# A change to a kernel

A Trainium2 kernel in Tile for eight cores. Each change is traced through the code before it is run; then its result is given, and at the end why.

## The inputs

From the reference program:

~~~python
D_MODEL = 1024
BATCH = 1
SEQ = 1024
DEPTH = 2
GRID_W = 64
CTX_LEN = 256
N_MIXERS = 4
ATT_HEADS = 8
ATT_DK = 64
ATT_DV = 2 * ATT_DK
ATT_QK_WIDTH = ATT_HEADS * 2 * ATT_DK
ATT_WIDTH = ATT_HEADS * ATT_DV
Q_BLOCK = 128
ROPE_BASE = 10000.0
CONF_WIDTH = D_MODEL
CONF_KW = 31
SC_WIDTH = D_MODEL
SC_KW = 3
POOL_WIDTH = D_MODEL
POOL_WINDOWS = (2, 4, 8, 16)
POOL_GROUP = POOL_WIDTH // len(POOL_WINDOWS)
DEEPNORM_ALPHA = (2 * DEPTH) ** 0.25
DEEPNORM_BETA = (8 * DEPTH) ** -0.25
LN_EPS = 1e-5
kernel_name = "hybrid_interleaved_diffusion_block"
_drawn_inputs = setup_float32
def setup_float32(seed: int = 0) -> dict:
    key = jax.random.key(0)
    ks = iter(jax.random.split(key, 64))
    nrm = lambda shape, s: jax.random.normal(next(ks), shape, jnp.float32) * s
    nA, nB, nC, nD = (_layers_of_kind(k) for k in range(N_MIXERS))
    D = D_MODEL
    return {
        "x": nrm((BATCH, SEQ, D), 1.0),
        "c": nrm((BATCH, D), 1.0),
        "ctx": nrm((BATCH, CTX_LEN, D), 1.0),
        "c_ctx": nrm((D,), 1.0),
        "mod_w": nrm((DEPTH, D, 3 * D), D ** -0.5),
        "mod_b": nrm((DEPTH, 3 * D), 0.02),
        "ln_g": 1.0 + nrm((DEPTH, D), 0.05),
        "ln_b": nrm((DEPTH, D), 0.02),
        "attn_w_in": nrm((nA, D, 2 * ATT_QK_WIDTH + 2 * ATT_WIDTH), D ** -0.5),
        "attn_w_out": nrm((nA, ATT_WIDTH, D), ATT_WIDTH ** -0.5 * DEEPNORM_BETA),
        "attn_lambda_q1": nrm((nA, ATT_DK), 0.1),
        "attn_lambda_k1": nrm((nA, ATT_DK), 0.1),
        "attn_lambda_q2": nrm((nA, ATT_DK), 0.1),
        "attn_lambda_k2": nrm((nA, ATT_DK), 0.1),
        "attn_subln_g": 1.0 + nrm((nA, ATT_DV), 0.05),
        "conf_w_in": nrm((nB, D, 3 * CONF_WIDTH), D ** -0.5),
        "conf_dw_w": nrm((nB, CONF_KW, CONF_WIDTH), CONF_KW ** -0.5),
        "conf_dw_b": nrm((nB, CONF_WIDTH), 0.02),
        "conf_ln_g": 1.0 + nrm((nB, CONF_WIDTH), 0.05),
        "conf_ln_b": nrm((nB, CONF_WIDTH), 0.02),
        "conf_w_out": nrm((nB, CONF_WIDTH, D), CONF_WIDTH ** -0.5 * DEEPNORM_BETA),
        "sc_w_in": nrm((nC, D, 4 * SC_WIDTH), D ** -0.5),
        "sc_conv_w": nrm((nC, SC_KW, SC_WIDTH), SC_KW ** -0.5),
        "sc_w_out": nrm((nC, SC_WIDTH, D), SC_WIDTH ** -0.5 * DEEPNORM_BETA),
        "pool_w_in": nrm((nD, D, 2 * POOL_WIDTH), D ** -0.5),
        "pool_w_group": nrm((nD, len(POOL_WINDOWS), POOL_GROUP, POOL_GROUP), POOL_GROUP ** -0.5),
        "pool_scale": 1.0 + nrm((nD, POOL_WIDTH), 0.1),
        "pool_w_out": nrm((nD, POOL_WIDTH, D), POOL_WIDTH ** -0.5 * DEEPNORM_BETA),
    }
def setup_float32(seed=0):
    import zlib
    import numpy as np
    out = dict(_drawn_inputs(seed))
    spreads = {}
    factors = {'mod_b': 5.643,
     'attn_lambda_q1': 200.0,
     'attn_lambda_q2': 45.952,
     'attn_lambda_k2': 23.464,
     'attn_subln_g': 8.0,
     'conf_dw_b': 8.0,
     'conf_ln_g': 8.0,
     'conf_ln_b': 29.984}
    for name, (base, spread) in spreads.items():
        noise = np.random.default_rng([zlib.crc32(name.encode()), seed]).standard_normal(out[name].shape)
        drawn = base * np.exp(spread * noise) if base else spread * noise
        out[name] = __import__('jax').numpy.asarray(drawn.astype(out[name].dtype))
    for name, factor in factors.items():
        out[name] = (out[name] * factor).astype(out[name].dtype)
    return out
def setup_inputs():
    return {k: jnp.asarray(v).astype(jnp.bfloat16) for k, v in setup_float32(0).items()}
~~~

## The kernel

This version passes the check below. Parts that the changes do not touch are left out, as marked.

~~~python
import math
import numpy as np
import ml_dtypes
import concourse.bass as bass
from concourse import mybir
from concourse.masks import make_identity
from concourse.libnrt import logical_to_physical_core_id, get_dma_mask_from_physical
BF = mybir.dt.bfloat16
F32 = mybir.dt.float32
AF = mybir.ActivationFunctionType
OP = mybir.AluOpType
AX = mybir.AxisListType
G = [list(range(8))]
W8 = ("core_a", "core_b", "hbm")
ALPHA = math.sqrt(2.0)
EPS = 1e-5
LR_LO, LR_HI = math.exp(-60.0), math.exp(60.0)
NSUM = 2048
def input_shard_spec():
    return {
        "x": (None, W8, None),
        "ctx": (None, W8, None),
        "c": (None, W8),
        "c_ctx": (W8,),
        "mod_w": (None, W8, None),
        "conf_dw_w": (None, None, W8),
        "conf_dw_b": (None, W8),
    }
def _consts():
# ... lines 30 to 34 left out
    ang = np.concatenate([ar, ar, ac, ac], -1).astype(np.float32)
    cos = np.concatenate([np.cos(ang).T] * 2, 0)
    sin = np.concatenate([np.sin(ang).T] * 2, 0)
    rm = np.zeros((128, 128), np.float32)
# ... lines 39 to 50 left out
    cb = np.concatenate([rm, e4, msk, sel], 1).astype(bf)
    return cb, cos.astype(bf), sin.astype(bf)
def kernel(tc, ins, outs):
    nc = tc.nc
# ... lines 55 to 60 left out
    with tc.sbuf_pool(name="sb", bufs=1) as sb, tc.sbuf_pool(name="wk", bufs=2) as wk, \
            tc.psum_pool(name="ps", bufs=1) as pp, \
            tc.manual_schedule(engines={mybir.EngineType.PE, mybir.EngineType.DVE, mybir.EngineType.Activation}):
        def S(shape, dt, name, tag=None):
            return sb.tile(shape, dt, name=name, tag=tag or name)
        def big():
            return pp.tile([128, 1024], F32, name="big", tag="big", bufs=2)
        def av(name):
            return pp.tile([128, 512], F32, name=name, tag="av", bufs=3)
        pre = [True]
        def misc(shape, dt):
            if pre[0]:
                return pp.tile(shape, dt, name="avm", tag="av", bufs=3)
            return pp.tile(shape, dt, name="misc", tag="misc", bufs=1)
# ... lines 75 to 87 left out
        ld(out=co[:], in_=ins["ctx"][0])
        ld(out=mbr[:], in_=ins["mod_b"].rearrange("l (i p) -> (l i) p", p=128))
        wact = S([1, 1], F32, "wact")
        nc.scalar.activation(wact[:], warm[0:1, 0:1], AF.Tanh)
        ident_t = S([128, 128], BF, "ident")
        make_identity(nc, ident_t[:])
        ident = ident_t[:]
        onesb_t = S([128, 128], BF, "onesb")
        onesf_t = S([128, 128], F32, "onesf")
        nc.gpsimd.memset(onesb_t[:], 1.0)
        nc.gpsimd.memset(onesf_t[:], 1.0)
        onesb, onesf = onesb_t[:], onesf_t[:]
        def fill(n):
            fp_ = pp.tile([128, 512], F32, name="fill", tag="misc", bufs=1)
            for _ in range(n):
                nc.tensor.matmul(fp_[:], lhsT=warm[:, 0:128], rhs=warm[:], start=True, stop=True)
        fill(5)
        def fill_big(n):
            fp_ = big()
            for _ in range(n):
                nc.tensor.matmul(fp_[:, 0:512], lhsT=warm[:, 0:128], rhs=warm[:], start=True, stop=True)
        wi = ins["attn_w_in"][0].rearrange("(k p) n -> p k n", p=128)
        wvz = S([128, 8, 256], BF, "wvz")
        wa = [S([128, 8, 128], BF, f"wa{j}") for j in range(2)]
        ld(out=wa[0][:], in_=wi[:, :, bass.ds(pid * 128, 128)])
        rm = cb[:, 0:128]
        e4 = cb[:, 128:160]
        msk = cb[0:32, 160:164]
        sel = cb[0:32, 164:172]
        mm = nc.tensor.matmul
        negh = S([128, 1], F32, "negh")
        nc.gpsimd.memset(negh[:], -0.5)
        inv = S([128, 1], BF, "inv")
        nc.gpsimd.memset(inv[:], 1.0 / 1024)
        def tr(o, i, idn):
            mm(o, lhsT=i, rhs=idn, start=True, stop=True, is_transpose=True)
        xT = S([128, 8, 128], BF, "xT")
        cxT = S([128, 8, 32], BF, "cxT")
        def xtr(j):
            tps = pp.tile([128, 2, 128], BF, name="tps", tag="av", bufs=3)
            for i in range(2):
                k = 2 * j + i
                tr(tps[:, i, :], xo[:, 128 * k:128 * k + 128], ident)
            nc.vector.tensor_copy(xT[:, 2 * j:2 * j + 2, :], tps[:])
        xtr(0)
        cth = S([128, 2], F32, "cth")
        nc.scalar.activation(cth[:], ccol[:], AF.Tanh, scale=0.5)
        chf = S([128, 2], F32, "chf")
        csl = S([128, 2], BF, "csl")
        nc.vector.tensor_scalar_mul(chf[:], ccol[:], 0.5)
        nc.vector.scalar_tensor_tensor(csl[:], cth[:], 1.0, chf[:], op0=OP.add, op1=OP.mult)
        xal = S([128, 4, 8, 2, 128], BF, "xal", "xal")
        xall = [xal[:, j] for j in range(4)]
        cal = S([128, 8, 8, 32], BF, "cal")
        def modpart(n, mw, mps, w):
            for i in range(n):
                last = mm(mps[:, i * w:i * w + w], lhsT=mw[:, 128 * i:128 * i + 128], rhs=csl[:, 0:w], start=(i == 0), stop=True,
                          skip_group_check=True)
            return last
        xtr(1)
        xtr(2)
        xtr(3)
        fill(1)
        mps0 = misc([128, 32], F32)
        colev = modpart(16, mw0, mps0, 2)
        col0 = S([128, 32], F32, "mcol0")
        nc.vector.tensor_copy(col0[:], mps0[:])
        cps_ = pp.tile([128, 8, 32], BF, name="ctps", tag="av", bufs=3)
        for k in range(8):
            tr(cps_[:, k, :], co[:, 128 * k:128 * k + 128], ident[0:32, 0:32])
        nc.vector.tensor_copy(cxT[:], cps_[:])
        mbp = misc([128, 48], BF)
        tr(mbp[:], mbr[:], ident[0:48, 0:48])
        mbc = S([128, 48], F32, "mbc")
        nc.vector.tensor_copy(mbc[:], mbp[:])
        for l in range(2):
            nc.vector.tensor_scalar_add(mbc[:, 24 * l + 8:24 * l + 16], mbc[:, 24 * l + 8:24 * l + 16], 1.0)
        fill(4)
        mcp0 = S([128, 8, 32], F32, "mcp0")
        with tc.collective(replica_groups=G, shared_outs=[xal[:], cal[:], mcp0[:]], sems=6) as cc:
            def agx(j):
                return cc.remote_dma_broadcast_einops(xall[j], xT[:, 2 * j:2 * j + 2, :], remote_sem=cc.sems[j],
                                                      repeat="R p k f -> S p R k f")
            n0 = agx(0)
            nr = cc.remote_dma_broadcast_einops(mcp0[:], col0[:], remote_sem=cc.sems[4], repeat="R p f -> S p R f")
            n1, n2, n3 = agx(1), agx(2), agx(3)
            n4 = cc.remote_dma_broadcast_einops(cal[:], cxT[:], remote_sem=cc.sems[5], repeat="R p k f -> S p R k f")
            cc.wait_inc(cc.sems[0], n0, acquire=[xall[0]])
            fence0 = cc.wait_inc(cc.sems[4], nr, acquire=[mcp0[:]])
            cc.wait_inc(cc.sems[1], n1, acquire=[xall[1]])
            cc.wait_inc(cc.sems[2], n2, acquire=[xall[2]])
            cc.wait_inc(cc.sems[3], n3, acquire=[xall[3]])
            fence1 = cc.wait_inc(cc.sems[5], n4, acquire=[cal[:]])
        def after(inst, fence):
            tc.add_manual_dep(inst.ins, fence.ins.name, mybir.DependencyInfo(mybir.DependencyClass.Sync, mybir.DependencyReason.DATA))
        def ldl(fence, **kw):
            after(nc.sync.dma_start(**kw), fence)
        ldl(colev, out=wa[1][:], in_=wi[:, :, bass.ds(pid * 128 + 1024, 128)])
        cos = S([128, 1024], BF, "cos")
        sin = S([128, 1024], BF, "sin")
        mwg = S([128, 1024], BF, "mwg", "mw")
        lq = S([64, 4], BF, "lq")
        sg = S([128, 1], BF, "sg")
        ldl(fence0, out=cb[:], in_=d_cb[:])
        ldl(fence0, out=cos[:], in_=d_cos[:])
        ldl(fence0, out=sin[:], in_=d_sin[:])
        ldl(fence0, out=wvz[:, :, 0:128], in_=wi[:, :, bass.ds(pid * 128 + 2048, 128)])
        ldl(fence0, out=mwg[:], in_=ins["mod_w"][0, :, 2048:3072])
        ldl(fence0, out=wvz[:, :, 128:256], in_=wi[:, :, bass.ds(pid * 128 + 3072, 128)])
        for j, n in enumerate(["attn_lambda_q1", "attn_lambda_k1", "attn_lambda_q2", "attn_lambda_k2"]):
            ldl(fence0, out=lq[:, j:j + 1], in_=ins[n].rearrange("o p -> p o"))
        ldl(fence0, out=sg[:], in_=ins["attn_subln_g"].rearrange("o p -> p o"))
        W = {}
        wc = []
        rowb = []
        def modsum(dst, src, bias):
            nc.vector.tensor_reduce(dst, src, axis=AX.X, op=OP.add)
            nc.vector.tensor_add(dst, dst, bias)
        def misc1(shape, dt):
            return pp.tile(shape, dt, name="misc", tag="misc", bufs=1)
        def gate_diag(l, g):
            gc = S([128, 8], F32, f"gatec{l}")
            nc.vector.tensor_scalar_mul(gc[:], g, 1.0 / ALPHA)
            gd = S([128, 8, 128], BF, f"gated{l}", "gated")
            for k in range(8):
                nc.vector.tensor_scalar_mul(gd[:, k, :], ident, gc[:, k:k + 1])
            W["gd", l] = gd
            W["gr", l] = S([128, 1024], BF, f"gater{l}", "gater")
        def gate_mm(l, h):
            ps = misc1([128, 512], F32)
            mm(ps[:], lhsT=onesb, rhs=W["gd", l][:, 4 * h:4 * h + 4, :].rearrange("p a b -> p (a b)"), start=True, stop=True)
            W["gps", l, h] = ps
        def gate_ev(l, h):
            nc.vector.tensor_copy(W["gr", l][:, 512 * h:512 * h + 512], W["gps", l, h][:])
        mc0 = S([128, 16, 2], F32, "mc0")
        modsum(mc0[:], mcp0[:].rearrange("p r (i w) -> p i w r", w=2), mbc[:, 0:16].unsqueeze(2).to_broadcast([128, 16, 2]))
        hx = [S([128, 1024], BF, f"hx{k}") for k in range(8)]
        hc = [S([128, 256], BF, f"hc{k}") for k in range(8)]
        qT = S([128, 1024], BF, "qT")
        kT = S([128, 1280], BF, "kT")
        qk0 = [big(), big()]
        qk1 = [av("qps1"), av("kps1")]
        def mod_x(k):
            xa = xall[k // 2]
            nc.vector.tensor_scalar(hx[k][:].rearrange("p (r f) -> p r f", r=8), xa[:, :, k % 2, 0:128],
                                    mc0[:, 8 + k, 0:1], mc0[:, k, 0:1], op0=OP.mult, op1=OP.add)
        def mod_c(k):
            nc.scalar.activation(hc[k][:].rearrange("p (r f) -> p r f", r=8), cal[:, :, k, :], AF.Identity,
                                 scale=mc0[:, 8 + k, 1:2], bias=mc0[:, k, 1:2])
        def proj(dst, w, h, kk):
            for k in kk:
                mm(dst[:, 0:512], lhsT=wa[w][:, k, :], rhs=hx[k][:, 512 * h:512 * h + 512], start=(k == 0), stop=(k == 7))
        qb = {}
        def evac(which, h):
            t = wk.tile([128, 512], BF, name="qb", bufs=4)
            src = (qk0, qk1)[h][which]
            nc.scalar.copy(t[:], src[:, 0:512])
            t1 = wk.tile([128, 512], BF, name="t1", bufs=4)
            (nc.vector if h == 0 else nc.gpsimd).tensor_tensor(out=t1[:], in0=t[:], in1=cos[:, 512 * h:512 * h + 512], op=OP.mult)
            qb[which, h] = t, t1
        def rope_mm(which, h, ps):
            mm(ps, lhsT=rm, rhs=qb[which, h][0][:], start=True, stop=True)
            qb[which, h] += (ps, wk.tile([128, 512], BF, name="t2"))
        def rope_sin(which, h):
            _, t1, ps, t2 = qb[which, h]
            nc.vector.tensor_mul(t2[:], ps, sin[:, 512 * h:512 * h + 512])
        def rope_add(which, h):
            _, t1, ps, t2 = qb[which, h]
            nc.vector.tensor_add((qT, kT)[which][:, 512 * h:512 * h + 512], t1[:], t2[:])
        for j in range(3):
            for k in (2 * j, 2 * j + 1):
                mod_x(k)
            for k in (2 * j, 2 * j + 1):
                proj(qk0[0], 0, 0, (k,))
                proj(qk1[0], 0, 1, (k,))
            for k in (2 * j, 2 * j + 1):
                proj(qk0[1], 1, 0, (k,))
                proj(qk1[1], 1, 1, (k,))
        for k in (6, 7):
            mod_x(k)
        for k in range(8):
            mod_c(k)
        kk = (6, 7)
        proj(qk0[0], 0, 0, kk)
        proj(qk0[1], 1, 0, kk)
        evac(0, 0)
        evac(1, 0)
        proj(qk1[1], 1, 1, kk)
        rope_mm(0, 0, qk0[0][:, 512:1024])
        proj(qk1[0], 0, 1, kk)
        evac(1, 1)
        evac(0, 1)
        rope_mm(1, 0, qk0[1][:, 512:1024])
        rope_sin(0, 0)
        rope_sin(1, 0)
        rope_add(0, 0)
        rope_add(1, 0)
        vts = [S([128, 129], BF, f"vt{t}") for t in range(10)]
        for t in range(10):
            nc.gpsimd.memset(vts[t][:, 128:129], 1.0)
        gz = S([128, 8, 128], F32, "gz")
        def pv(t, ps=None):
            ps = ps or misc1([128, 128], F32)[:]
            for k in range(8):
                mm(ps, lhsT=hx[k][:, 128 * t:128 * t + 128], rhs=wvz[:, k, 0:128], start=(k == 0), stop=(k == 7))
            nc.vector.tensor_copy(vts[t][:, 0:128], ps)
        def pz_mm(t, ps):
            for i in range(2):
                for k in range(8):
                    mm(ps[:, i, :], lhsT=hx[k][:, 128 * (t + i):128 * (t + i) + 128], rhs=wvz[:, k, 128:256],
                       start=(k == 0), stop=(k == 7))
        def pz_th(ps):
            th = wk.tile([128, 2, 128], F32, name="thz", bufs=2)
            nc.scalar.activation(th[:], ps, AF.Tanh, scale=0.5)
            return th
        def pz_gz(t, ps, th):
            nc.vector.scalar_tensor_tensor(gz[:, t:t + 2, :], th[:], 1.0, ps, op0=OP.add, op1=OP.mult)
        def pz(t):
            ps = misc1([128, 2, 128], F32)
            pz_mm(t, ps)
            pz_gz(t, ps[:], pz_th(ps[:]))
        def vctx():
            ps = misc1([128, 256], F32)
            for i in range(2):
                for k in range(8):
                    mm(ps[:, 128 * i:128 * i + 128], lhsT=hc[k][:, 128 * i:128 * i + 128], rhs=wvz[:, k, 0:128],
                       start=(k == 0), stop=(k == 7))
            for i in range(2):
                nc.vector.tensor_copy(vts[8 + i][:, 0:128], ps[:, 128 * i:128 * i + 128])
        def rsqrt_(dst, var, eps):
            n = dst.shape[1]
            ve = wk.tile([128, 4], F32, name="ve")
            nc.vector.tensor_scalar_add(ve[:, 0:n], var, eps)
            nc.gpsimd.tensor_tensor(out=dst, in0=ve[:, 0:n], in1=negh[:].to_broadcast([128, n]), op=OP.pow)
        def fold_sg():
            sgc = S([128, 1], F32, "sgc")
            nc.vector.tensor_scalar_mul(sgc[:], sg[:], 0.4)
            nc.vector.tensor_scalar_mul(W["gr", 0][:], W["gr", 0][:], sgc[:])
        def prep_lambda():
            lpf = S([64, 2], F32, "lpf")
            nc.vector.tensor_mul(lpf[:, 0:1], lq[:, 0:1], lq[:, 1:2])
            nc.vector.tensor_mul(lpf[:, 1:2], lq[:, 2:3], lq[:, 3:4])
            lps = misc1([128, 2], F32)
            mm(lps[:], lhsT=onesf[0:64, :], rhs=lpf[:], start=True, stop=True)
            le = S([128, 2], F32, "le")
            lsb = S([128, 2], F32, "lsb")
            nc.vector.tensor_copy(lsb[:], lps[:])
            nc.scalar.activation(le[:], lsb[:], AF.Exp)
            nlam = S([128, 1], F32, "nlam")
            nc.vector.scalar_tensor_tensor(nlam[:], le[:, 1:2], -0.2, le[:, 0:1], op0=OP.add, op1=OP.subtract)
            W["nlam"] = nlam
        def prep_vec():
            vps = misc1([128, 33], BF)
            tr(vps[:], vrow[:], ident[0:33, 0:33])
            vcol = S([128, 33], F32, "vcol")
            nc.vector.tensor_copy(vcol[:], vps[:])
            W["vcol"] = vcol
        def prep_mod1():
            mc1 = S([128, 24], F32, "mc1")
            modsum(mc1[:], mcp1[:].rearrange("p r i -> p i r"), mbc[:, 24:48])
            vcol = W["vcol"]
            acol = S([128, 8], F32, "acol")
            bcol = S([128, 8], F32, "bcol")
            nc.vector.tensor_mul(acol[:], vcol[:, 16:24], mc1[:, 8:16])
            nc.vector.tensor_mul(bcol[:], vcol[:, 24:32], mc1[:, 8:16])
            nc.vector.tensor_add(bcol[:], bcol[:], mc1[:, 0:8])
            W["acol"], W["bcol"] = acol, bcol
            gate_diag(1, mc1[:, 16:24])
        def prep_conv():
            wrep = S([32, 4, 4, 32], BF, "wrep")
            nc.vector.tensor_tensor(out=wrep[:], in0=wcr[:].rearrange("p (g c) -> p g c", g=4).unsqueeze(2).to_broadcast([32, 4, 4, 32]),
                                    in1=msk.unsqueeze(1).unsqueeze(3).to_broadcast([32, 4, 4, 32]), op=OP.mult)
            W["wrep"] = wrep
        def prep_conv2():
            wrep = W["wrep"]
            wps = misc1([128, 32], F32)
            for g in range(4):
                mm(wps[:, 8 * g:8 * g + 8], lhsT=wrep[:, g].rearrange("p s c -> p (s c)"), rhs=sel, start=True, stop=True)
            wcol = S([128, 32], BF, "wcol")
            nc.vector.tensor_copy(wcol[:], wps[:])
            w4 = S([128, 32, 32], BF, "w4")
            nc.gpsimd.tensor_tensor(out=w4[:], in0=wcol[:].unsqueeze(2).to_broadcast([128, 32, 32]),
                                    in1=e4.unsqueeze(1).to_broadcast([128, 32, 32]), op=OP.mult)
            W["w4"] = w4
        def gfold(l, key, ks):
            def f():
                w = wo if l == 0 else W["wco"]
                for k in ks:
                    nc.vector.tensor_mul(w[:, k, :], w[:, k, :], W["gr", l][:])
            return f
        kcps = misc1([128, 256], F32)
        for k in range(8):
            mm(kcps[:], lhsT=wa[1][:, k, :], rhs=hc[k][:], start=(k == 0), stop=(k == 7))
        nc.scalar.copy(kT[:, 1024:1280], kcps[:])
        gmp = misc1([128, 8], F32)
# ... lines 383 to 411 left out
        def gate0_sum():
            g0 = S([128, 8], F32, "g0")
            modsum(g0[:], gcp[:].rearrange("p r i -> p i r"), mbc[:, 16:24])
            gate_diag(0, g0[:])
        rope_mm(1, 1, av("rk1")[:])
        rope_mm(0, 1, av("rq1")[:])
        rope_sin(1, 1)
        rope_sin(0, 1)
        pv(0)
        pre[0] = False
# ... lines 422 to 427 left out
        def score(s):
            qh, kt = s // 10, s % 10
            sp = big()
            ks = slice(128 * kt, 128 * kt + 128)
            for m in range(2):
                hp = slice(64 * m, 64 * m + 64)
                mm(sp[:, 512 * m:512 * m + 512], lhsT=kT[hp, ks], rhs=qT[hp, 512 * qh:512 * qh + 512], start=True, stop=True)
            p = wk.tile([128, 1024], BF, name="pexp", bufs=4)
            nc.scalar.activation(p[:], sp[:], AF.Exp, scale=0.125)
            pts[s] = p
        def slot(b, i):
            q, m = i // 2, i % 2
            bank, c = (m, q) if q < 3 else (2, m)
            return b[bank][:, 129 * c:129 * c + 129]
        def attend(s):
            qh, kt = s // 10, s % 10
            if kt == 0:
                accs[qh] = [av(f"acc{b}") for b in range(3)]
            p = pts[s]
            for i in range(8):
                c0 = 512 * (i % 2) + 128 * (i // 2)
                mm(slot(accs[qh], i), lhsT=p[:, c0:c0 + 128], rhs=vts[kt][:], start=(kt == 0 and i in (0, 1, 6)),
                   stop=(kt == 9), skip_group_check=True)
        def NB(b):
            return 3 if b < 2 else 2
        def view(acc, b):
            return acc[b][:, 0:129 * NB(b)].rearrange("p (a c) -> p a c", c=129)
        def rows(qh):
            lr = lrs[:, 8 * qh:8 * qh + 8]
            lr2 = lr.rearrange("p (m q) -> p m q", m=2)
            for b, dst in enumerate((lr[:, 0:3], lr[:, 4:7], lr2[:, :, 3])):
                nc.vector.reciprocal(dst, view(accs[qh], b)[:, :, 128])
            lm = S([128, 4], F32, f"lm{qh}")
            nc.vector.tensor_scalar_mul(lm[:], lr[:, 4:8], W["nlam"][:])
            return lr, lm
        def diag_dg(qh):
            W["dg"] = wk.tile([128, 4, 128], BF, name="dg", bufs=1)
            for i in range(4):
                nc.vector.tensor_scalar_mul(W["dg"][:, i, :], ident, rs[:, 4 * qh + i:4 * qh + i + 1])
        def diag_t(qh, ptiles, copies):
            for i in range(4):
                t = ptiles[i // 2]
                mm(t[:, 128 * (i % 2):128 * (i % 2) + 128], lhsT=og[:, 4 * qh + i, :], rhs=W["dg"][:, i, :], start=True, stop=True)
            for j in range(2):
                copies[j](yT[:, 4 * qh + 2 * j:4 * qh + 2 * j + 2, :].rearrange("p a b -> p (a b)"), ptiles[j])
        def load_silu():
            t = wk.tile([1, 1], F32, name="wact2")
            nc.scalar.activation(t[:], warm[0:1, 0:1], AF.Silu)
        def combine(qh):
            lr, lm = rows(qh)
            if qh == 1:
                W["pz", 4] = misc1([128, 2, 128], F32)
                W["pz", 6] = zt[0][:, 512:768].rearrange("p (a b) -> p a b", a=2)
                pz_mm(4, W["pz", 4])
                inr = S([128, 16], F32, "inr")
                nc.vector.tensor_scalar(inr[:], lrs[:], LR_HI, None, op0=OP.is_lt)
                cnt = S([128, 1], F32, "cnt")
                nc.vector.scalar_tensor_tensor(inr[:], lrs[:], LR_LO, inr[:], op0=OP.is_gt, op1=OP.mult, accum_out=cnt[:])
                W["gps"] = zt[0][0:1, 0:1]
                mm(W["gps"], lhsT=cnt[:], rhs=onesf[:, 0:1], start=True, stop=True)
                pz_mm(6, W["pz", 6])
            W["o", qh] = S([128, 4, 128], F32, f"o{qh}")
            for i in range(4):
                t0 = wk.tile([128, 128], F32, name="t0", bufs=4)
                nc.scalar.activation(t0[:], slot(accs[qh], 2 * i)[:, 0:128], AF.Copy, scale=lr[:, i:i + 1])
                nc.vector.scalar_tensor_tensor(W["o", qh][:, i, :], slot(accs[qh], 2 * i + 1)[:, 0:128], lm[:, i:i + 1], t0[:],
                                               op0=OP.mult, op1=OP.add)
        def sumsq(qh, i, act=False):
            if i == 0:
                W["ss", qh] = S([128, 4], F32, f"ss{qh}")
            o = W["o", qh][:, i, :]
            jk = wk.tile([128, 128], F32, name="jk")
            if act:
                nc.scalar.activation(jk[:], o, AF.Square, scale=1.0 / math.sqrt(512.0), accum_out=W["ss", qh][:, i:i + 1])
            else:
                nc.vector.scalar_tensor_tensor(jk[:], o, 1.0 / (512 if qh else 128), o, op0=OP.mult, op1=OP.mult,
                                               accum_out=W["ss", qh][:, i:i + 1])
        def gated(qh, i, e):
            e.tensor_tensor(out=og[:, 4 * qh + i, :], in0=W["o", qh][:, i, :], in1=gz[:, 4 * qh + i, :], op=OP.mult)
        def post0b():
            for i in range(4):
                sumsq(0, i)
            rsqrt_(rs[:, 0:4], W["ss", 0][:], EPS)
            for i in range(4):
                gated(0, i, nc.gpsimd)
        def post0c():
            pt = misc1([128, 512], F32)
            diag_t(0, (pt[:, 0:256], pt[:, 256:512]), (nc.vector.tensor_copy, nc.vector.tensor_copy))
        def safe_attention():
            qz = S([128, 2, 128], BF, "qz", "jk0")
            nc.vector.memset(qz[:], 0.0)
            with tc.For_i(0, 8) as qt:
                for m in range(2):
                    hp = slice(64 * m, 64 * m + 64)
                    nc.vector.tensor_copy(qz[hp, m, :], qT[hp, bass.ds(qt * 128, 128)])
                ls = wk.tile([128, 4], F32, name="ls")
                mx = wk.tile([128, 4], F32, name="mxs")
                acc = av("sacc")
                for m in range(2):
                    sa, sc = big(), big()
                    q = qz[:, m, :]
                    mm(sa[:, 0:512], lhsT=q, rhs=kT[:, 0:512], start=True, stop=True)
                    mm(sa[:, 512:1024], lhsT=q, rhs=kT[:, 512:1024], start=True, stop=True)
                    mm(sc[:, 0:256], lhsT=q, rhs=kT[:, 1024:1280], start=True, stop=True)
                    nc.vector.tensor_reduce(mx[:, 0:1], sa[:], axis=AX.X, op=OP.max)
                    nc.vector.tensor_reduce(mx[:, 1:2], sc[:, 0:256], axis=AX.X, op=OP.max)
                    nc.vector.tensor_tensor(out=mx[:, 2:3], in0=mx[:, 0:1], in1=mx[:, 1:2], op=OP.max)
                    nc.vector.tensor_scalar_mul(mx[:, 3:4], mx[:, 2:3], -0.125)
                    pa = wk.tile([128, 1024], BF, name="pa", tag="pexp", bufs=4)
                    pb = wk.tile([128, 1024], BF, name="pb", tag="pexp", bufs=4)
                    nc.scalar.activation(pa[:], sa[:], AF.Exp, scale=0.125, bias=mx[:, 3:4])
                    nc.scalar.activation(pb[:, 0:256], sc[:, 0:256], AF.Exp, scale=0.125, bias=mx[:, 3:4])
                    for k2 in range(5):
                        tpp = misc([128, 2, 128], BF)
                        for i in range(2):
                            kt = 2 * k2 + i
                            tr(tpp[:, i, :], pa[:, 128 * kt:128 * kt + 128] if kt < 8 else pb[:, 128 * (kt - 8):128 * (kt - 8) + 128], ident)
                        pT = wk.tile([128, 2, 128], BF, name="pT", tag="t1", bufs=4)
                        nc.vector.tensor_copy(pT[:], tpp[:])
                        for i in range(2):
                            mm(acc[:, 256 * m:256 * m + 129], lhsT=pT[:, i, :], rhs=vts[2 * k2 + i][:],
                               start=(k2 == 0 and i == 0), stop=(k2 == 4 and i == 1))
                    nc.vector.reciprocal(ls[:, m:m + 1], acc[:, 256 * m + 128:256 * m + 129])
                nc.vector.tensor_mul(ls[:, 2:3], ls[:, 1:2], W["nlam"][:])
                t0 = wk.tile([128, 128], F32, name="st0", tag="t0", bufs=4)
                nc.vector.tensor_scalar_mul(t0[:], acc[:, 0:128], ls[:, 0:1])
                oo = wk.tile([128, 128], F32, name="so", tag="t0", bufs=4)
                nc.vector.scalar_tensor_tensor(oo[:], acc[:, 256:384], ls[:, 2:3], t0[:], op0=OP.mult, op1=OP.add)
                jk = wk.tile([128, 128], F32, name="sjk", tag="jk")
                nc.vector.scalar_tensor_tensor(jk[:], oo[:], 1.0 / 128, oo[:], op0=OP.mult, op1=OP.mult, accum_out=ls[:, 3:4])
                rr = wk.tile([128, 4], F32, name="srs")
                rsqrt_(rr[:, 0:1], ls[:, 3:4], EPS)
                nc.vector.scalar_tensor_tensor(og[:, bass.ds(qt, 1), :].rearrange("p a b -> p (a b)"), oo[:], rr[:, 0:1],
                                               gz[:, bass.ds(qt, 1), :].rearrange("p a b -> p (a b)"), op0=OP.mult, op1=OP.mult)
            nc.vector.memset(rs[:], 2.0)
            tp = misc([128, 4, 128], BF)
            for i in range(4):
                tr(tp[:, i, :], og[:, i, :], ident)
            nc.vector.tensor_copy(yT[:, 0:4, :], tp[:])
        hooks = {s: [lambda s=s: pv(s + 3)] for s in range(5)}
        hooks[0] += [lambda: rope_add(1, 1), lambda: rope_add(0, 1)]
        hooks[3] += [gate0_sum]
        hooks[8] = [fold_sg]
        hooks[5] = [vctx]
        hooks[4] = [lambda: gate_ev(0, 0)] + hooks[4]
        hooks[7] = [lambda: gate_ev(0, 1), prep_conv]
        hooks[9] = [gfold(0, 0, (0,))]
        hooks[10] = [gfold(0, 0, (1,)), gfold(0, 0, (2,))]
        hooks[11] = [gfold(0, 0, (3,))]
        hooks[12] = [post0b, gfold(0, 0, (4,))]
        hooks[13] = [gfold(0, 0, (5,))]
        hooks[14] = [gfold(0, 0, (6,))]
        hooks[15] = [lambda: diag_dg(0), gfold(0, 0, (7,))]
        hooks[17] = [post0c]
        before = {6: lambda: pz(0), 8: lambda: pz(2)}
        after_ = {3: lambda: gate_mm(0, 0), 4: prep_lambda, 6: lambda: gate_mm(0, 1), 9: lambda: combine(0), 11: prep_conv2, 13: prep_vec, 16: load_silu}
        score(0)
        score(1)
        pv(1, av("pv1")[:, 0:128])
        pv(2)
        for s in range(20):
            if s in before:
                before[s]()
            if s < 18 and s % 2 == 0:
                score(s + 2)
                score(s + 3)
            for f in hooks.get(s, ()):
                f()
            attend(s)
            if s in after_:
                after_[s]()
        zt = [big(), big()]
        combine(1)
        sumsq(1, 0, True)
        sumsq(1, 1, True)
        nc.scalar.activation(gz[:, 4:6, :], W["pz", 4][:], AF.Silu)
        flag = S([1, 1], mybir.dt.int32, "flag")
        nc.scalar.copy(flag[:], W["gps"])
        sumsq(1, 2)
        sumsq(1, 3)
        nc.scalar.activation(gz[:, 6:8, :], W["pz", 6], AF.Silu)
        rsqrt_(rs[:, 4:8], W["ss", 1][:], EPS / 4)
        for i in range(4):
            gated(1, i, nc.vector)
        modpart(24, mw1, zt[1][:, 0:24], 1)
        col1 = S([128, 24], F32, "mcol1")
        nc.scalar.copy(col1[:], zt[1][:, 0:24])
        mcp1 = S([128, 8, 24], F32, "mcp1")
        fv = nc.values_load(flag[0:1, 0:1], min_val=0, max_val=NSUM)
        with tc.If(fv < NSUM):
            safe_attention()
        pt1 = [big(), big()]
        diag_dg(1)
        diag_t(1, [t[:, 0:256] for t in pt1], (nc.vector.tensor_copy, nc.vector.tensor_copy))
        load_silu()
        yA = S([128, 8, 128], BF, "yA", "xT")
        with tc.collective(replica_groups=G, shared_outs=[yA[:], mcp1[:]], sems=2) as cc:
            n1 = cc.remote_dma_broadcast_einops(mcp1[:], col1[:], remote_sem=cc.sems[1], repeat="R p f -> S p R f")
            n = cc.remote_dma_broadcast_einops(yA[:], yT[:], remote_sem=cc.sems[0], rearrange="R p S f -> S p R f")
            cc.wait_inc(cc.sems[1], n1, acquire=[mcp1[:]])
            fence3 = cc.wait_inc(cc.sems[0], n, acquire=[yA[:]])
        u4 = S([128, 4, 1056], BF, "u4", "mw")
        vcol, w4 = W["vcol"], W["w4"]
        g0r, b0r = rowb
        wco = S([128, 8, 1024], BF, "wco", "xal")
        ldl(fence3, out=wco[:], in_=ins["conf_w_out"][0].rearrange("(k p) n -> p k n", p=128))
        W["wco"] = wco
        g1r = S([128, 1024], BF, "ln_g1", "cos")
        b1r = S([128, 1024], BF, "ln_b1", "sin")
        ldl(fence3, out=g1r[:], in_=ins["ln_g"][1].partition_broadcast(128))
        ldl(fence3, out=b1r[:], in_=ins["ln_b"][1].partition_broadcast(128))
        GR = ((0, 512), (512, 384), (896, 128))
        xps = [av(f"xp{g}") for g in range(3)]
        for ps, (c0, n) in zip(xps, GR):
            mm(ps[:, 0:n], lhsT=ident, rhs=xo[:, c0:c0 + n], start=True, stop=False)
        fill(4)
        prep_mod1()
        acol, bcol = W["acol"], W["bcol"]
        nc.vector.memset(u4[:, :, 0:16], 0.0)
        nc.vector.memset(u4[:, :, 1036:1056], 0.0)
        st0 = S([128, 3, 6], F32, "st0")
        for g, (ps, (c0, n)) in enumerate(zip(xps, GR)):
            for k in range(8):
                mm(ps[:, 0:n], lhsT=yA[:, k, :], rhs=wo[:, k, c0:c0 + n], start=False, stop=(k == 7))
            nc.vector.bn_stats(st0[:, g, :], ps[:, 0:n])
        tps2 = [big(), big()]
        W["gps1"] = tps2[1][:, 0:512], tps2[1][:, 512:1024]
        for h in range(2):
            mm(W["gps1"][h], lhsT=onesb, rhs=W["gd", 1][:, 4 * h:4 * h + 4, :].rearrange("p a b -> p (a b)"),
               start=True, stop=True)
        fill(4)
        mv0 = S([128, 2], F32, "mv0")
        nc.vector.bn_aggr(mv0[:], st0[:])
# ... lines 661 to 664 left out
        xc = [S([128, 512], BF, f"xc{h}", f"wa{h}") for h in range(2)]
        nc.scalar.activation(xc[0][:], xps[0][:], AF.Identity, bias=nmu0[:])
        nc.vector.tensor_scalar(xc[1][:, 0:384], xps[1][:, 0:384], mv0[:, 0:1], None, op0=OP.subtract)
        nc.scalar.activation(xc[1][:, 384:512], xps[2][:, 0:128], AF.Identity, bias=nmu0[:])
        dg0 = S([128, 128], BF, "dg0")
        nc.vector.tensor_scalar_mul(dg0[:], ident, rst0[:])
# ... lines 671 to 677 left out
        for k in range(8):
            if (k // 2) % 2:
                nc.scalar.activation(h1[k][:], tb[k], AF.Identity, scale=acol[:, k:k + 1], bias=bcol[:, k:k + 1])
            else:
                nc.vector.tensor_scalar(h1[k][:], tb[k], acol[:, k:k + 1], bcol[:, k:k + 1], op0=OP.mult, op1=OP.add)
        for h in range(2):
            nc.vector.tensor_copy(W["gr", 1][:, 512 * h:512 * h + 512], W["gps1"][h])
        gfold(1, 1, range(4))()
        x1 = S([128, 1024], BF, "x1", "hx1")
        for h in range(2):
            nc.scalar.activation(x1[:, 512 * h:512 * h + 512], xc[h][:], AF.Copy, scale=rst0[:])
        nc.gpsimd.tensor_tensor(out=x1[:], in0=x1[:], in1=g0r[:], op=OP.mult)
        nc.gpsimd.tensor_tensor(out=x1[:], in0=x1[:], in1=b0r[:], op=OP.add)
        uT = S([128, 8, 128], BF, "uT", "hx2")
        for j in range(2):
# ... lines 693 to 700 left out
            th = wk.tile([128, 512], F32, name="thg", tag="th")
            nc.scalar.activation(th[:], gg[:], AF.Tanh, scale=0.5)
            for e in range(2):
                nc.vector.scalar_tensor_tensor(uT[:, 4 * j + 2 * e:4 * j + 2 * e + 2, :].rearrange("p a b -> p (a b)"),
                                               th[:, 256 * e:256 * e + 256], 1.0, gas[e][:, 0:256], op0=OP.add, op1=OP.mult)
            if j == 0:
                gfold(1, 1, range(4, 8))()
        with tc.collective(replica_groups=G, shared_outs=[u4[:]], sems=1) as cc:
            n = 0
# ... lines 710 to 725 left out
        def stats(hs):
            for k in range(hs.start, hs.stop):
                for a, src in enumerate((cv, sq)):
                    mm(stp[:, k, a:a + 1], lhsT=src[:, k, :], rhs=inv[:], start=(k == 0 and a == 0), stop=True,
                       skip_group_check=True)
        prev = None
        for t0_, n in ((0, 512), (512, 384), (896, 128)):
# ... lines 733 to 739 left out
            hs = slice(t0_ // 128, (t0_ + n) // 128)
            nc.scalar.activation(cv[:, hs, :].rearrange("p a b -> p (a b)"), cps[:, 0:n], AF.Identity, bias=vcol[:, 32:33])
            nc.vector.tensor_mul(sq[:, hs, :], cv[:, hs, :], cv[:, hs, :])
            prev = hs
# ... lines 744 to 756 left out
        me = S([128, 2], F32, "me")
        nc.vector.tensor_reduce(me[:], sta[:].rearrange("p r a -> p a r"), axis=AX.X, op=OP.add)
        meb = S([128, 1], BF, "meb")
        nc.scalar.copy(meb[:], me[:, 0:1])
        nm2 = S([128, 1], F32, "nm2")
        nc.vector.scalar_tensor_tensor(nm2[:], me[:, 0:1], -1.0, me[:, 0:1], op0=OP.mult, op1=OP.mult)
        va = S([128, 1], F32, "va")
        nc.vector.scalar_tensor_tensor(va[:], me[:, 1:2], EPS, nm2[:], op0=OP.add, op1=OP.add)
        rst = S([128, 1], BF, "rst")
        nc.gpsimd.tensor_tensor(out=rst[:], in0=va[:], in1=negh[:], op=OP.pow)
        bps = [misc1([128, 128], F32), big()]
        bst = [S([128, 128], BF, f"bst{a}") for a in range(2)]
# ... lines 769 to 778 left out
        def sub_(a, b):
            nc.vector.tensor_sub(n1[:, a:b, :], ct[:, a:b, :], bc[0].to_broadcast([128, b - a, 128]))
        def mul_(a, b):
            nc.vector.tensor_mul(n1[:, a:b, :], n1[:, a:b, :], bc[1].to_broadcast([128, b - a, 128]))
            for k in range(a, b):
                nc.scalar.activation(thv[:, k, :], n1[:, k, :], AF.Silu, scale=vcol[:, k:k + 1], bias=vcol[:, 8 + k:9 + k])
        def gate_(a, b):
            nc.vector.tensor_mul(y2[:, a:b, :], thv[:, a:b, :], zs[:, a:b, :])
# ... lines 787 to 789 left out
        nc.scalar.copy(bst[1][:], bps[1][:, 0:128])
        fill(4)
        mul_(0, 1)
        mul_(1, 2)
# ... lines 794 to 801 left out
        gate_(6, 8)
        for kk in ((0,), (1,), (2, 3), (4, 5, 6, 7)):
            for ps, (c0, n) in zip(fps, GR):
                for k in kk:
                    mm(ps[:, 0:n], lhsT=y2[:, k, :], rhs=wco[:, k, c0:c0 + n], start=False, stop=(k == 7))
        st1 = S([128, 3, 6], F32, "st1")
# ... lines 808 to 817 left out
        xh = S([128, 512], BF, "xh", "hx3")
        nc.vector.scalar_tensor_tensor(tf[:], fps[0][:], mv1[:, 0:1], g1r[:, 0:512], op0=OP.subtract, op1=OP.mult)
        nc.scalar.activation(xh[:, 0:384], fps[1][:, 0:384], AF.Identity, bias=nmu1[:])
        nc.scalar.activation(xh[:, 384:512], fps[2][:, 0:128], AF.Identity, bias=nmu1[:])
        for q in range(2):
            cs = slice(256 * q, 256 * q + 256)
            nc.scalar.activation(xh[:, cs], xh[:, cs], AF.Copy, scale=rst1[:])
            nc.vector.scalar_tensor_tensor(xf[:, cs], tf[:, cs], rst1[:], b1r[:, cs], op0=OP.mult, op1=OP.add)
        for q in range(2):
            cs = slice(256 * q, 256 * q + 256)
# ... lines 828 to 830 left out
        NP = 4
        CW = 1024 // NP
        with tc.collective(replica_groups=G, shared_outs=[wo[:]], sems=NP) as cc:
            for arm in tc.SwitchCoreId([mybir.EngineType.Pool], n=128):
# ... lines 835 to 838 left out
                if me_ == 0:
# ... lines 840 to 842 left out
                    for i in range(NP):
                        cc.wait_inc(cc.sems[i], tot, acquire=[wo[:, :, CW * i:CW * i + CW]])
                else:
                    for i in range(NP):
                        cs = slice(CW * i, CW * i + CW)
# ... lines 848 to 855 left out
~~~

## The check

Each version is built for the chip and then run in the instruction-level simulator with its race detector on. The run must end, and the outputs must be finite and agree with the reference within bounds. A version can fail by a data race, a semaphore race, a deadlock, NaN or inf, wrong values, a read of memory that it has not written, or a refusal by the build. The simulator fills memory that was never written with NaN and refuses most reads of bytes that still belong to an earlier tile. Tile gives a tile its slot at its first write; tiles of one tag take their slots in the order in which the code first writes them, while other ready work may be reordered; a deadlock over slots is found when the kernel is built.

## Change 1, to the kernel above

~~~diff
--- before.py
+++ after.py
@@ -162,7 +162,7 @@
         nc.vector.tensor_copy(mbc[:], mbp[:])
         for l in range(2):
             nc.vector.tensor_scalar_add(mbc[:, 24 * l + 8:24 * l + 16], mbc[:, 24 * l + 8:24 * l + 16], 1.0)
-        fill(4)
+        fill(7)
         mcp0 = S([128, 8, 32], F32, "mcp0")
         with tc.collective(replica_groups=G, shared_outs=[xal[:], cal[:], mcp0[:]], sems=6) as cc:
             def agx(j):
@@ -232,8 +232,8 @@
             nc.vector.tensor_scalar(hx[k][:].rearrange("p (r f) -> p r f", r=8), xa[:, :, k % 2, 0:128],
                                     mc0[:, 8 + k, 0:1], mc0[:, k, 0:1], op0=OP.mult, op1=OP.add)
         def mod_c(k):
-            nc.scalar.activation(hc[k][:].rearrange("p (r f) -> p r f", r=8), cal[:, :, k, :], AF.Identity,
-                                 scale=mc0[:, 8 + k, 1:2], bias=mc0[:, k, 1:2])
+            nc.vector.tensor_scalar(hc[k][:].rearrange("p (r f) -> p r f", r=8), cal[:, :, k, :],
+                                    mc0[:, 8 + k, 1:2], mc0[:, k, 1:2], op0=OP.mult, op1=OP.add)
         def proj(dst, w, h, kk):
             for k in kk:
                 mm(dst[:, 0:512], lhsT=wa[w][:, k, :], rhs=hx[k][:, 512 * h:512 * h + 512], start=(k == 0), stop=(k == 7))
@@ -243,7 +243,7 @@
             src = (qk0, qk1)[h][which]
             nc.scalar.copy(t[:], src[:, 0:512])
             t1 = wk.tile([128, 512], BF, name="t1", bufs=4)
-            (nc.vector if h == 0 else nc.gpsimd).tensor_tensor(out=t1[:], in0=t[:], in1=cos[:, 512 * h:512 * h + 512], op=OP.mult)
+            nc.vector.tensor_tensor(out=t1[:], in0=t[:], in1=cos[:, 512 * h:512 * h + 512], op=OP.mult)
             qb[which, h] = t, t1
         def rope_mm(which, h, ps):
             mm(ps, lhsT=rm, rhs=qb[which, h][0][:], start=True, stop=True)
@@ -254,31 +254,22 @@
         def rope_add(which, h):
             _, t1, ps, t2 = qb[which, h]
             nc.vector.tensor_add((qT, kT)[which][:, 512 * h:512 * h + 512], t1[:], t2[:])
-        for j in range(3):
-            for k in (2 * j, 2 * j + 1):
-                mod_x(k)
-            for k in (2 * j, 2 * j + 1):
-                proj(qk0[0], 0, 0, (k,))
-                proj(qk1[0], 0, 1, (k,))
-            for k in (2 * j, 2 * j + 1):
-                proj(qk0[1], 1, 0, (k,))
-                proj(qk1[1], 1, 1, (k,))
-        for k in (6, 7):
+        for k in range(8):
             mod_x(k)
+            proj(qk0[0], 0, 0, (k,))
+            proj(qk1[0], 0, 1, (k,))
+        evac(0, 0)
+        evac(0, 1)
+        proj(qk0[1], 1, 0, range(4))
+        rope_mm(0, 0, qk0[0][:, 512:1024])
+        rope_sin(0, 0)
+        proj(qk0[1], 1, 0, range(4, 8))
         for k in range(8):
             mod_c(k)
-        kk = (6, 7)
-        proj(qk0[0], 0, 0, kk)
-        proj(qk0[1], 1, 0, kk)
-        evac(0, 0)
         evac(1, 0)
-        proj(qk1[1], 1, 1, kk)
-        rope_mm(0, 0, qk0[0][:, 512:1024])
-        proj(qk1[0], 0, 1, kk)
+        proj(qk1[1], 1, 1, range(8))
         evac(1, 1)
-        evac(0, 1)
         rope_mm(1, 0, qk0[1][:, 512:1024])
-        rope_sin(0, 0)
         rope_sin(1, 0)
         rope_add(0, 0)
         rope_add(1, 0)
@@ -569,18 +560,19 @@
         hooks[3] += [gate0_sum]
         hooks[8] = [fold_sg]
         hooks[5] = [vctx]
-        hooks[4] = [lambda: gate_ev(0, 0)] + hooks[4]
-        hooks[7] = [lambda: gate_ev(0, 1), prep_conv]
-        hooks[9] = [gfold(0, 0, (0,))]
-        hooks[10] = [gfold(0, 0, (1,)), gfold(0, 0, (2,))]
-        hooks[11] = [gfold(0, 0, (3,))]
-        hooks[12] = [post0b, gfold(0, 0, (4,))]
-        hooks[13] = [gfold(0, 0, (5,))]
-        hooks[14] = [gfold(0, 0, (6,))]
-        hooks[15] = [lambda: diag_dg(0), gfold(0, 0, (7,))]
+        hooks[7] = [lambda: gate_ev(0, 0)]
+        hooks[9] = [lambda: gate_ev(0, 1), prep_conv]
+        hooks[10] = [fold_sg, gfold(0, 0, (0,))]
+        hooks[11] = [gfold(0, 0, (1,))]
+        hooks[12] = [post0b, gfold(0, 0, (2,))]
+        hooks[13] = [gfold(0, 0, (3,))]
+        hooks[14] = [gfold(0, 0, (4,))]
+        hooks[15] = [lambda: diag_dg(0), gfold(0, 0, (5,))]
+        hooks[16] = [gfold(0, 0, (6,))]
         hooks[17] = [post0c]
+        hooks[18] = [gfold(0, 0, (7,))]
         before = {6: lambda: pz(0), 8: lambda: pz(2)}
-        after_ = {3: lambda: gate_mm(0, 0), 4: prep_lambda, 6: lambda: gate_mm(0, 1), 9: lambda: combine(0), 11: prep_conv2, 13: prep_vec, 16: load_silu}
+        after_ = {4: prep_lambda, 6: lambda: gate_mm(0, 0), 8: lambda: gate_mm(0, 1), 9: lambda: combine(0), 11: prep_conv2, 13: prep_vec, 16: load_silu}
         score(0)
         score(1)
         pv(1, av("pv1")[:, 0:128])
~~~

### Trace

1. The hunks in order.
 - `fill(4)` becomes `fill(7)` before the first collective: three more matmuls into the one-bank `misc` tile.
 - `mod_c` moves from ScalarE to VectorE, reading `cal` and `mc0`, writing `hc[k]`.
 - `evac` always forms `t1` on VectorE; half 1 used GpSimd.
 - The projection loop is reordered: `qk0`, `qk1`, `qb`, `t1`, `t2`, and the rope matmuls into columns 512:1024 of `qk0`.
 - `hooks`/`after_`: `gate_mm(0, 0)` goes from 3 to 6, `gate_mm(0, 1)` from 6 to 8, `gate_ev(0, 0)` from 4 to 7, `gate_ev(0, 1)` from 7 to 9. `prep_conv` goes to 9, the `gfold` entries shift, and `fold_sg` is added at 10. The context line `hooks[8] = [fold_sg]` remains.

2. `fill(7)`. Each matmul is `start=True, stop=True` into `fp_[:]`, [128, 512] F32, exactly one bank. Does anything else want that bank? `pre[0]` is still True, so `misc(...)` allocates from `av`; the next `misc` user is `kcps`, much later on the same PE queue. Nobody reads the fill. Closed.

3. `mod_c`. Are the operands legal? The input `cal[:, :, k, :]` is [128, 8, 32] BF in SBUF; the output `hc[k]` viewed as `p (r f)` is [128, 8, 32]. The two scalars `mc0[:, 8 + k, 1:2]` and `mc0[:, k, 1:2]` are [128, 1] F32, of one dtype as the Trainium skill's VectorE scalar-operand section requires. One tensor input, all starting at partition 0, so no quadrant question. Scale then bias matches `op0=OP.mult, op1=OP.add`. `cal` is acquired by `fence1`'s wait, and Tile tracks that tile. For k=0 the scalars are columns 8 and 0, for k=3 columns 11 and 3, for k=7 columns 15 and 7, all inside 16. Closed.

4. Projection values. Is any accumulation broken? For k=0, `qk0[0]` and `qk1[0]` start; k=3 accumulates; k=7 stops. `qk0[1]` does `range(4)` then `range(4, 8)`; start only at k=0, stop only at k=7. Between them `rope_mm(0, 0, qk0[0][:, 512:1024])` starts a group, but in the second 2 KiB bank of `qk0[0]`. The skill's PSUM page limits what `first_mm` clears to the bank of its output, so the open group in `qk0[1]` survives. `qk1[1]` runs all eight k at once. Closed.

5. Could the new order deadlock? VectorE order: the eight `mod_x`, t1(0,0), t1(0,1), `rope_sin(0, 0)`, the eight `mod_c`, t1(1,0), t1(1,1), `rope_sin(1, 0)`, the adds. PE order: projection q, half of k, rope(0,0), rest of k, `qk1[1]`, rope(1,0). t1(0,0) needs the ACT copy, which needs q at k=7, which needs `mod_x(7)`, earlier on VectorE. `rope_sin(0, 0)` needs rope(0,0), which needs ACT's `t` and earlier PE work. t1(1,1) needs `qk1[1]`, which needs `hx`. No edge points forward.

6. Slots. `qb` and `t1` have four buffers for four evacuations. `t2` has two: written in order (0,0), (1,0), (1,1), (0,1). The third needs `rope_add(0, 0)` done and the fourth `rope_add(1, 0)`; both adds precede `rope_sin(1, 1)` on VectorE. `av` order is `qps1`, `kps1`, `rk1`, `rq1`; the first two are first written by k=0 of q and then by `qk1[1]`, in that order. `rk1` uses the third slot, and `rq1` waits for `qps1`'s ACT read in `evac(0, 1)`, already issued. All the waits are on earlier work. Closed.

7. `misc` order in the main loop: `pv(3)` to `pv(7)` at s=0..4, `prep_lambda` after 4, `vctx` at 5, `pz(0)` before 6, `gate_mm(0, 0)` after 6, read by `gate_ev(0, 0)` in hook 7, then `pz(2)` before 8, `gate_mm(0, 1)` after 8, read in hook 9, `prep_conv2` after 11, `prep_vec` after 13, `post0c` at 17. Is a `gps` tile still live when the next `misc` tile is written? Hook 7 precedes `before[8]`, and hook 9 precedes `after_[11]`. It holds. `prep_conv` at 9 precedes `prep_conv2`, so `W["wrep"]` exists.

8. The row `W["gr", 0]`. Who writes its bytes before each read? It is created in `gate_diag`, called by `gate0_sum` at s=3, without a write. `gate_ev` writes `W["gr", l][:, 512 * h:512 * h + 512]`: columns 0:512 at s=7, columns 512:1024 at s=9. Does hook 8 read between them? The line `hooks[8] = [fold_sg]` is neither deleted nor reassigned below; no later printed assignment has key 8. `fold_sg` does `nc.vector.tensor_scalar_mul(W["gr", 0][:], W["gr", 0][:], sgc[:])` over all 1024 columns.

9. Could the scheduler move it after `gate_ev(0, 1)`? `tc.manual_schedule` lists VectorE, so its code order holds: `gate_ev(0, 0)`, `fold_sg`, `gate_ev(0, 1)`. Moreover `gate_mm(0, 1)` is only issued after `attend(8)`, behind hook 8 in code. Could the right half hold earlier data? Tag `gater` has one buffer, and its other tile, `gater1`, comes with `prep_mod1`, far later. So columns 512:1024 are never written at s=8: 512 BF elements on each of 128 partitions. The suspicion stands.

10. What follows from that read? If the read were let through, the product in the right half would be made from NaN filler, but `gate_ev(0, 1)` at s=9 overwrites those columns. Then `fold_sg` at s=10 multiplies the row again. Columns 0:512 therefore carry (0.4·sg)² and columns 512:1024 carry 0.4·sg once. With `attn_subln_g` scaled by 8, 0.4·sg is about 3.2, so half of the folded `wo` would be about 3.2 times too large. That is a second, later fault, in the values. The second `sgc` reuses its slot after VectorE's earlier read, so no cycle there.

11. The remaining `gfold` calls: k=0 at 10 comes after `fold_sg` in that list, k=1 at 11, k=2..5 at 12..15, k=6 at 16, k=7 at 18. Each k is folded once, before `yA` meets `wo`. `diag_dg(0)` stays at 15 before `post0c` at 17. Closed.

12. Weighing: the projection rewrite and slot orders hold. The leftover `fold_sg` at s=8 reads the unwritten half of `W["gr", 0]` on every schedule, ahead of the doubled scale. The forecast is a refusal at a read of never-written memory; wrong values would follow if the run went on.

Verdict before the run: it reads memory that it has not written, or goes out of bounds (chance of passing: 3 in 100).

### Result

The version read memory that it had not written, or went out of bounds.

~~~text
concourse.bass_interp.WorkerFailure: Worker process crashed during simulation: 1 (exit code 1), 2 (exit code 1), 3 (exit code 1), 4 (exit code 1), 5 (exit code 1), 6 (exit code 1), 7 (exit code 1), 8 (exit code 1)
Worker 1 raised RuntimeError: Attempt to read data for sbuf tensor gater0_587 (id: 108) accessed memory that's partially uninitialized
(The other workers' errors are in this exception's `raised`, and on stderr.)
~~~

## Trying a fix

Steps 8 and 9 found this fault. The message's tensor gater0_587 is the tile "gater0" that gate_diag stores as W["gr", 0], and "partially uninitialized" is its right half at slot 8. A repair must leave one fold_sg, the one at slot 10; the leftover at slot 8 also brings step 10's double scale.

~~~diff
--- before.py
+++ after.py
@@ -559,5 +559,4 @@
         hooks[0] += [lambda: rope_add(1, 1), lambda: rope_add(0, 1)]
         hooks[3] += [gate0_sum]
-        hooks[8] = [fold_sg]
         hooks[5] = [vctx]
         hooks[7] = [lambda: gate_ev(0, 0)]
~~~

With hook 8 gone, both gate_ev writes, at slots 7 and 9, precede the only fold_sg at 10, and every gfold of wo comes after it, so neither the unwritten read nor the squared scale remains. No code reads hooks[8] by key; the loop uses hooks.get. The remaining risk is a fault hidden behind the crash: the order of the misc, t1 and t2 slots, traced as sound, or a left-out line that edits the hooks. Chance of passing: 88 in 100.

The patched version passed the check.

The pass confirms that one `fold_sg`, at s=10 after both `gate_ev` calls, is enough; the patched version was not run on a chip. Deleting the leftover line cures both the unwritten read and the repeated scale. It adds no order and gives up nothing that the change set out to do. The forecast's mention of left-out lines that edit the hooks was a guess, named only as a risk.

## Why change 1 failed

The rule that decides the case is the checker's: a VectorE read may touch only bytes that have been written, even where its result is overwritten later. Before the change `gate_ev(0, 0)` ran at s=4 and `gate_ev(0, 1)` at s=7, both ahead of the fold at s=8, which was then the only one.

On a chip (not run) the stray product would be overwritten by `gate_ev(0, 1)`. The same leftover line scales columns 0:512 twice, though: by the code the folded `wo` would be wrong there, about 3.2 times too large. So more than the checker objects.

The trace in hindsight. The trace's forecast was right, and steps 8 and 9 decided it. The second fault, in step 10, comes from the same leftover line; the patched version folds once, so it does not have it. The pass of the patched version in the simulator also bears out steps 3 to 7 there: the VectorE `mod_c`, the reordered projections, the `t2` and `av` slots and the `misc` order raised no complaint.

To carry over. When a list of hooks is rescheduled by reassigning keys, look for an old key that the diff leaves in place: the step may run twice, and the first time before all of its operand has been written.
